# A change to a kernel

A Trainium2 kernel in Tile for eight cores. Each change is traced through the code before it is run; then its result is given, and at the end why.

## The inputs

From the reference program:

~~~python
D_MODEL = 1024
BATCH = 1
SEQ = 512
DEPTH = 1
GRID_W = 64
CTX_LEN = 256
CONV_DIM = D_MODEL
CONV_WIDTH = 31
MLSTM_HEADS = 4
MLSTM_DIM = 2 * D_MODEL
MLSTM_HEAD_DIM = MLSTM_DIM // MLSTM_HEADS
QK_CONV_WIDTH = 5
CHUNK = 128
D_FF = 4 * D_MODEL
N_MOD = 6
EPS = 1e-6
M_INIT = -1e30
IN_SIZES = (CONV_DIM, CONV_DIM, MLSTM_DIM, MLSTM_DIM, MLSTM_DIM, MLSTM_DIM, 4 * MLSTM_HEADS, D_MODEL, D_MODEL)
IN_DIM = sum(IN_SIZES)
IN_SPLITS = tuple(sum(IN_SIZES[:i + 1]) for i in range(len(IN_SIZES) - 1))
kernel_name = 'hybrid_conformer_mlstm_prefix_dit'
_first_inputs = setup_float32
_narrow_inputs = setup_float32
~~~

The reference program's inputs, by name, type and shape, before any split over the cores:

~~~text
x: bfloat16 [1, 512, 1024]
c: bfloat16 [1, 1024]
ctx: bfloat16 [1, 256, 1024]
c_ctx: bfloat16 [1024]
w_mod: bfloat16 [1, 1024, 6144]
b_mod: bfloat16 [1, 6144]
norm1_g: bfloat16 [1, 1024]
w_in: bfloat16 [1, 1024, 12304]
mlstm_gate_b: bfloat16 [1, 16]
qk_conv_w: bfloat16 [1, 5, 4096]
conv_dw_w: bfloat16 [1, 31, 1024]
conv_ln_g: bfloat16 [1, 1024]
conv_ln_b: bfloat16 [1, 1024]
w_conv_out: bfloat16 [1, 1024, 1024]
mlstm_norm_g: bfloat16 [1, 2048]
w_mlstm_out: bfloat16 [1, 2048, 1024]
w_out: bfloat16 [1, 1024, 1024]
norm2_g: bfloat16 [1, 1024]
w_ff1: bfloat16 [1, 1024, 4096]
w_ff2: bfloat16 [1, 4096, 1024]
final_g: bfloat16 [1024]
~~~

## The kernel

This version passes the check below.

~~~python
import concourse.bass as bass
from concourse import mybir
from concourse.libnrt import TRN2_NUM_CORES_PER_NODE as NODE
from concourse.libnrt import PhysicalAddress, get_dma_mask_from_physical, logical_to_physical_core_id
from concourse.replica_groups import get_hbm_peer
BF = mybir.dt.bfloat16
I32 = mybir.dt.int32
POOL = mybir.EngineType.Pool
F32 = mybir.dt.float32
ALU = mybir.AluOpType
ACTF = mybir.ActivationFunctionType
G8 = [list(range(8))]
NEG = -1.0e30
EPS = 1e-6
def input_shard_spec():
    return {
        "w_ff1": (None, None, ("core_a", "core_b", "hbm")),
        "w_ff2": (None, ("core_a", "core_b", "hbm"), None),
    }
def kernel(tc, ins, outs):
    nc = tc.nc
    pid = nc.partition_id()
    hd = pid // 2
    jh = pid % 2
    w_in = ins["w_in"][0, :, :]
    V, S, P = nc.vector, nc.scalar, nc.tensor
    def kview(ap):
        return ap.rearrange("(k p) n -> p k n", p=128)
    sb = tc.tile_pool(name="sb", bufs=1)
    psp = tc.tile_pool(name="ps", bufs=8, space=bass.MemoryType.PSUM)
    with sb as sb, psp as psp, tc.manual_schedule(engines={mybir.EngineType.PE, mybir.EngineType.DVE, mybir.EngineType.Activation, mybir.EngineType.SP, POOL}):
        uid = [0]
        def T(shape, dt=BF, name=None, tag=None):
            uid[0] += 1
            return sb.tile(shape, dt, name=f"{name or 't'}_{uid[0]}", tag=tag or name)
        def PS(shape, dt=F32):
            uid[0] += 1
            return psp.tile(shape, dt, name=f"ps_{uid[0]}", tag="ps")
        dma = nc.sync.dma_start
        def after(ins, on):
            tc.add_manual_dep(ins.ins, on.ins.name, mybir.DependencyInfo(mybir.DependencyClass.Sync, mybir.DependencyReason.DATA), reason="load behind exchange")
        def rsqrt_steps(dst, src, scale, shape, nm):
            v = T(shape, F32, nm + "_v")
            y = T(shape, F32, nm + "_y")
            a = T(shape, F32, nm + "_a")
            V.tensor_scalar(v[:], src, scale, EPS, ALU.mult, ALU.add)
            yield
            vi, yi = v[:].bitcast(I32), y[:].bitcast(I32)
            V.tensor_scalar(yi, vi, -0.5, float(0x5F3759DF), ALU.mult, ALU.add)
            for it in range(2):
                yield
                V.scalar_tensor_tensor(a[:], y[:], -0.5, y[:], ALU.mult, ALU.mult)
                yield
                V.tensor_tensor(a[:], a[:], v[:], ALU.mult)
                yield
                V.scalar_tensor_tensor(dst if it == 1 else y[:], a[:], 1.5, y[:], ALU.add, ALU.mult)
        def rsqrt(dst, src, scale):
            S.activation(dst, src, ACTF.Sqrt, scale=scale, bias=epst[:])
            V.reciprocal(dst, dst)
        def table(func):
            S.activation(warm[:], warm[:], func)
        adma = nc.scalar.dma_start
        rowsA = T([16, 128], BF, "rowsA")
        rowsN = T([16, 128], BF, "rowsN")
        dma(out=rowsA[0:8, :], in_=ins["c"][0, :].rearrange("(k p) -> k p", p=128))
        adma(out=rowsA[8:16, :], in_=ins["c_ctx"][:].rearrange("(k p) -> k p", p=128))
        adma(out=rowsN[0:8, :], in_=ins["norm1_g"][0, :].rearrange("(k p) -> k p", p=128))
        xall = T([128, 6, 1024], BF, "xall")
        xv = ins["x"][0, :, :].rearrange("(i p) n -> p i n", p=128)
        dma(out=xall[:, 2:4, :], in_=xv[:, 0:2, :])
        wm1 = T([128, 8, 256], BF, "wm1")
        dma(out=wm1[:], in_=kview(ins["w_mod"][0, :, bass.ds(pid * 256, 256)]))
        dma(out=rowsN[8:10, :], in_=ins["b_mod"][0, bass.ds(pid * 256, 256)].rearrange("(k p) -> k p", p=128))
        dma(out=xall[:, 4:6, :], in_=xv[:, 2:4, :])
        own = pid * 256
        peer = hd * 512 + (1 - jh) * 256
        wk = T([128, 8, 256], BF, "wk")
        dma(out=wk[:], in_=kview(w_in[:, bass.ds(own + 4096, 256)]))
        wg16 = T([128, 8, 16], BF, "wg16")
        dma(out=wg16[:], in_=kview(w_in[:, 10240:10256]))
        gb16 = T([128, 16], BF, "gb16")
        dma(out=gb16[:], in_=ins["mlstm_gate_b"][0:1, :].to_broadcast([128, 16]))
        rowsQ = T([15, 256], BF, "rowsQ")
        for r0, c0 in ((0, own + 2048), (5, own), (10, peer)):
            dma(out=rowsQ[r0:r0 + 5, :], in_=ins["qk_conv_w"][0, :, bass.ds(c0, 256)])
        ones_bf = T([128, 128], BF, "ones_bf")
        nc.gpsimd.memset(ones_bf[:], 1.0)
        idb = T([128, 128], BF, "idb")
        nc.gpsimd.affine_select(idb[:], ones_bf[:], [[-1, 128]], ALU.is_equal, 0.0, base=0, channel_multiplier=1)
        warm = T([128, 1], F32, "warm")
        V.memset(warm[:], 0.0)
        epst = T([128, 1], F32, "epst")
        V.memset(epst[:], EPS)
        S.activation(warm[:], warm[:], ACTF.Exp)
        rowsB = T([128, 128], BF, "rowsB")
        nc.gpsimd.memset(rowsB[:], 0.0)
        idf = T([128, 128], F32, "idf")
        jf = T([128, 128], F32, "jf")
        onesf = T([128, 128], F32, "onesf")
        triU = T([128, 128], F32, "triU")
        triL = T([128, 128], F32, "triL")
        V.memset(onesf[:], 1.0)
        nc.gpsimd.affine_select(idf[:], onesf[:], [[-1, 128]], ALU.is_equal, 0.0, base=0, channel_multiplier=1)
        LAT = 258
        hT = T([128, 8, 772], BF, "hT")
        V.memset(hT[:, :, 256:258], 0.0)
        V.memset(hT[:, :, 770:772], 0.0)
        kpre = T([128, 2, 774], BF, "kpre")
        V.memset(kpre[:], 0.0)
        zerosf = T([128, 896], BF, "zerosf", tag="D")
        V.memset(zerosf[:], 80.0)
        pwu = PS([128, 512])
        def spin(ps, n):
            for _ in range(n):
                P.matmul(ps, ones_bf[:], kpre[:, 0, 0:512], start=True, stop=True, skip_group_check=True)
        spin(pwu[:], 2)
        pA = PS([128, 16], BF)
        P.transpose(pA[:], rowsA[:], idb[0:16, 0:16])
        spin(pwu[:], 9)
        vc = T([128, 16], F32, "vc")
        V.tensor_copy(vc[:], pA[:])
        ct = T([128, 16], F32, "ct")
        S.activation(ct[:], vc[:], ACTF.Exp, scale=-1.0)
        table(ACTF.Sqrt)
        V.tensor_scalar(ct[:], ct[:], 1.0e30, 1.0, ALU.min, ALU.add)
        V.reciprocal(ct[:], ct[:])
        csil = T([128, 8, 2], BF, "csil")
        V.tensor_tensor(csil[:], ct[:].rearrange("p (v k) -> p k v", v=2), vc[:].rearrange("p (v k) -> p k v", v=2), ALU.mult)
        pA2 = PS([128, 10], BF)
        P.transpose(pA2[:], rowsN[0:10, :], idb[0:10, 0:10])
        pm1 = PS([128, 2, 2])
        for i in range(2):
            for k in range(8):
                P.matmul(pm1[:, i, :], wm1[:, k, i * 128:(i + 1) * 128], csil[:, k, :], start=(k == 0), stop=(k == 7))
        ss = T([128, 6], F32, "ss")
        rr = T([128, 6], F32, "rr")
        dgx = T([128, 6, 128], BF, "dgx")
        def square(i, on_dve):
            junk = T([128, 1024], BF, f"junk{i}", tag=("nM", "mb")[int(on_dve)])
            if on_dve:
                V.scalar_tensor_tensor(junk[:], xall[:, i, :], 1.0, xall[:, i, :], ALU.mult, ALU.mult, accum_out=ss[:, i:i + 1])
            else:
                S.activation(junk[:], xall[:, i, :], ACTF.Square, accum_out=ss[:, i:i + 1])
        def diag(b, n):
            rsqrt(rr[:, b:b + n], ss[:, b:b + n], 1.0 / 1024)
            for i in range(b, b + n):
                V.tensor_scalar(dgx[:, i, :], idb[:], rr[:, i:i + 1], None, ALU.mult)
        square(2, False)
        square(3, True)
        diag(2, 2)
        vA = T([128, 10], F32, "vA")
        V.tensor_copy(vA[:], pA2[:])
        m1s = T([128, 2, 2], F32, "m1s")
        V.tensor_tensor(m1s[:], pm1[:], vA[:, 8:10].unsqueeze(2).to_broadcast([128, 2, 2]), ALU.add)
        m1r = T([128, 8, 4], F32, "m1r")
        with tc.collective(replica_groups=G8, shared_outs=[m1r[:]], sems=1) as cc:
            (rs,) = cc.sems
            cc.remote_dma_broadcast_einops(m1r[:], m1s[:].rearrange("p a b -> p (a b)"), remote_sem=rs, repeat="R p f -> S p R f")
            cc.wait_inc(rs, 16, acquire=[m1r[:]])
        mod1 = cc.last_trigger
        wv = T([128, 8, 256], BF, "wv")
        after(dma(out=wv[:], in_=kview(w_in[:, bass.ds(own + 6144, 256)])), mod1)
        after(dma(out=xall[:, 0:2, :], in_=ins["ctx"][0, :, :].rearrange("(i p) n -> p i n", p=128)), mod1)
        wq = T([128, 8, 512], BF, "wq")
        after(dma(out=wq[:, :, 0:256], in_=kview(w_in[:, bass.ds(own + 2048, 256)])), mod1)
        after(dma(out=wq[:, :, 256:512], in_=kview(w_in[:, bass.ds(peer + 2048, 256)])), mod1)
        wm2 = T([128, 8, 512], BF, "wm2")
        after(dma(out=wm2[:], in_=kview(ins["w_mod"][0, :, bass.ds(2048 + pid * 512, 512)])), mod1)
        dma(out=rowsB[0:31, :], in_=ins["conv_dw_w"][0, :, bass.ds(pid * 128, 128)])
        for r0, nm in ((64, "norm2_g"), (72, "conv_ln_g"), (80, "conv_ln_b")):
            dma(out=rowsB[r0:r0 + 8, :], in_=ins[nm][0, :].rearrange("(k p) -> k p", p=128))
        dma(out=rowsB[88:96, :], in_=ins["final_g"][:].rearrange("(k p) -> k p", p=128))
        dma(out=rowsB[96:98, :], in_=ins["mlstm_norm_g"][0, bass.ds(own, 256)].rearrange("(k p) -> k p", p=128))
        dma(out=rowsB[98:100, :], in_=ins["mlstm_norm_g"][0, bass.ds(peer, 256)].rearrange("(k p) -> k p", p=128))
        dma(out=rowsB[100:104, :], in_=ins["b_mod"][0, bass.ds(2048 + pid * 512, 512)].rearrange("(k p) -> k p", p=128))
        w0 = T([128, 8, 128], BF, "w0")
        w1 = T([128, 8, 128], BF, "w1")
        w7 = T([128, 8, 128], BF, "w7")
        w8 = T([128, 8, 128], BF, "w8")
        wo = T([128, 8, 512], BF, "wo")
        for w_, c0 in ((w1, 1024), (w0, 0)):
            after(dma(out=w_[:], in_=kview(w_in[:, bass.ds(c0 + pid * 128, 128)])), mod1)
        late = []
        late.append(dma(out=wo[:, :, 0:256], in_=kview(w_in[:, bass.ds(own + 8192, 256)])))
        late.append(dma(out=wo[:, :, 256:512], in_=kview(w_in[:, bass.ds(peer + 8192, 256)])))
        for w_, c0 in ((w7, 10256), (w8, 11280)):
            late.append(dma(out=w_[:], in_=kview(w_in[:, bass.ds(c0 + pid * 128, 128)])))
        xo = T([64, 1024], BF, "xo")
        for j in range(2):
            late.append(dma(out=xo[j * 32:(j + 1) * 32, :], in_=ins["x"][0, bass.ds(pid * 32 + j * 256, 32), :]))
        wco = T([128, 8, 1024], BF, "wco")
        late.append(dma(out=wco[:], in_=kview(ins["w_conv_out"][0, :, :])))
        wmo = T([128, 4, 1024], BF, "wmo")
        for i, r0 in enumerate((own, peer)):
            late.append(dma(out=wmo[:, 2 * i:2 * i + 2, :], in_=kview(ins["w_mlstm_out"][0, bass.ds(r0, 256), :])))
        for d_ in late:
            after(d_, mod1)
        nc.gpsimd.affine_select(triU[:], onesf[:], [[1, 128]], ALU.is_ge, 0.0, base=0, channel_multiplier=-1)
        nc.gpsimd.affine_select(triL[:], onesf[:], [[-1, 128]], ALU.is_ge, 0.0, base=0, channel_multiplier=1)
        nc.gpsimd.affine_select(jf[:], onesf[:], [[1, 128]], ALU.is_equal, 0.0, base=-127, channel_multiplier=1)
        mA = m1r[:].rearrange("p r (i v) -> p (r i) v", v=2)
        gsc = T([128, 8, 2], F32, "gsc")
        shf = T([128, 8, 2], F32, "shf")
        def modulate(dst, src, k, v, on_dve):
            if on_dve:
                V.tensor_scalar(dst, src, gsc[:, k, v:v + 1], shf[:, k, v:v + 1], ALU.mult, ALU.add)
            else:
                S.activation(dst, src, ACTF.Identity, bias=shf[:, k, v:v + 1], scale=gsc[:, k, v:v + 1])
        square(4, False)
        square(5, True)
        diag(4, 2)
        V.scalar_tensor_tensor(gsc[:], mA[:, 8:16, :], 1.0, vA[:, 0:8].unsqueeze(2).to_broadcast([128, 8, 2]), ALU.add, ALU.mult)
        V.tensor_copy(shf[:], mA[:, 0:8, :])
        pts = [PS([128, 512]) for _ in range(8)]
        for b in range(2):
            for k in range(8):
                for q in (2 * b, 2 * b + 1):
                    P.matmul(pts[k][:, q * 128:(q + 1) * 128], xall[:, 2 + q, k * 128:(k + 1) * 128], dgx[:, 2 + q, :], start=True, stop=True, skip_group_check=True)
        for k in range(8):
            modulate(hT[:, k, LAT:LAT + 512], pts[k][:], k, 0, k % 2 == 0)
        def ctx_part():
            for kk in range(4):
                pt = PS([128, 2, 256])
                for k in (2 * kk, 2 * kk + 1):
                    for q in range(2):
                        P.matmul(pt[:, k % 2, q * 128:(q + 1) * 128], xall[:, q, k * 128:(k + 1) * 128], dgx[:, q, :], start=True, stop=True, skip_group_check=True)
                for k in (2 * kk, 2 * kk + 1):
                    modulate(hT[:, k, 0:256], pt[:, k % 2, :], k, 1, k % 2 == 1)
        def scol(st):
            return st * 128 if st < 2 else LAT + (st - 2) * 128
        def proj(ps, w, c0, rhs_of):
            for k in range(8):
                P.matmul(ps, w[:, k, c0:c0 + 128], rhs_of(k), start=(k == 0), stop=(k == 7))
        lat = lambda k: hT[:, k, LAT:LAT + 512]
        gt = {}
        def gates():
            gps = PS([128, 6, 16])
            for st in range(6):
                for k in range(8):
                    P.matmul(gps[:, st, :], hT[:, k, scol(st):scol(st) + 128], wg16[:, k, :], start=(k == 0), stop=(k == 7))
            gall = T([128, 6, 16], F32, "gall")
            V.tensor_tensor(gall[:], gps[:], gb16[:].unsqueeze(1).to_broadcast([128, 6, 16]), ALU.add)
            g4 = T([128, 4, 6], F32, "g4")
            V.tensor_copy(g4[:].rearrange("p g s -> p s g").unsqueeze(3), gall[:].rearrange("p s (g h) -> p s g h", h=4)[:, :, :, bass.ds(hd, 1)])
            gi = T([128, 2, 2, 6], F32, "gi")
            V.tensor_copy(gi[:, :, 0, :], g4[:, 0:2, :])
            V.tensor_copy(gi[:, :, 1, 0:2], g4[:, 2:4, 1::-1])
            V.tensor_copy(gi[:, :, 1, 2:6], g4[:, 2:4, 5:1:-1])
            icol, fcol = gi[:, 0, :, :], gi[:, 1, :, :]
            fab = T([128, 2, 6], F32, "fab")
            S.activation(fab[:], fcol, ACTF.Abs)
            S.activation(fab[:], fab[:], ACTF.Exp, scale=-1.0)
            S.activation(fab[:], fab[:], ACTF.Ln, bias=1.0)
            yield
            lf = T([128, 2, 6], F32, "lf")
            V.scalar_tensor_tensor(lf[:], fcol, 0.0, fab[:], ALU.min, ALU.subtract)
            ex = T([128, 2, 6], F32, "ex")
            V.memset(ex[:, :, 0:1], 0.0)
            for d in range(2):
                V.tensor_tensor_scan(ex[:, d, 1:6], onesf[:, 0:5], lf[:, d, 0:5], 0.0, ALU.mult, ALU.add)
            yield
            Fps = PS([128, 2, 6])
            for d in range(2):
                P.matmul(Fps[:, d, :], (triU, triL)[d][:], lf[:, d, :], start=True, stop=False)
                P.matmul(Fps[:, d, :], onesf[:], ex[:, d, :], start=False, stop=True)
            AF = T([128, 2, 2, 12], F32, "AF")
            V.memset(AF[:], 0.0)
            for d in range(2):
                V.tensor_tensor(AF[:, 0, d, 6 * d:6 * d + 6], icol[:, d, :], Fps[:, d, :], ALU.subtract)
                V.tensor_copy(AF[:, 1, d, 6 * d:6 * d + 6], Fps[:, d, :])
            yield
            r12 = T([12, 2, 128], F32, "r12")
            for kd in range(2):
                pr = PS([12, 128])
                P.matmul(pr[:], AF[:, kd, 0, :], idf[:], start=True, stop=False)
                P.matmul(pr[:], AF[:, kd, 1, :], jf[:], start=False, stop=True)
                V.tensor_copy(r12[:, kd, :], pr[:])
            sc12 = T([12, 128], F32, "sc12")
            V.tensor_tensor_scan(sc12[:], r12[:, 0, :], r12[:, 0, :], NEG, ALU.max, ALU.max)
            yield
            ptm = PS([1, 12])
            P.matmul(ptm[:], sc12[:, 127:128], idf[0:12, 0:12], start=True, stop=True)
            crf = T([1, 12], F32, "crf")
            negr = T([1, 5], F32, "negr")
            V.memset(negr[:], NEG)
            V.memset(crf[:], NEG)
            for d in range(2):
                V.tensor_tensor_scan(crf[:, 6 * d + 1:6 * d + 6], ptm[:, 6 * d:6 * d + 5], negr[:], NEG, ALU.max, ALU.max)
            yield
            pcr = PS([12, 1])
            P.matmul(pcr[:], crf[:], onesf[0:1, 0:1], start=True, stop=True)
            crc = T([12, 1], F32, "crc")
            V.tensor_copy(crc[:], pcr[:])
            Mr = T([12, 128], BF, "Mr")
            V.tensor_scalar(Mr[:], sc12[:], crc[:], -1.0, ALU.max, ALU.mult)
            m12 = T([12, 2, 128], F32, "m12")
            V.tensor_tensor(m12[:, 0, :], r12[:, 1, :], Mr[:], ALU.subtract)
            V.tensor_copy(m12[:, 1, :], m12[:, 0, ::-1])
            sel = T([12, 4, 128], BF, "sel")
            selc = T([12, 4], F32, "selc")
            for i in range(2):
                V.tensor_copy(selc[:, i:i + 1], idf[0:12, bass.ds(jh * 2 + (2 + i), 1)])
                V.tensor_copy(selc[:, 2 + i:3 + i], idf[0:12, bass.ds((11 - i) - jh * 2, 1)])
            V.tensor_copy(sel[:], selc[:].unsqueeze(2).to_broadcast([12, 4, 128]))
            yield
            nM = T([128, 2, 256], F32, "nM")
            pb = PS([128, 4, 128])
            for q in range(4):
                P.matmul(pb[:, q, :], sel[:, q, :], Mr[:], start=True, stop=True)
            V.tensor_copy(nM[:, 0, :], pb[:, 0:2, :].rearrange("p a b -> p (a b)"))
            for i in range(2):
                V.tensor_copy(nM[:, 1, i * 128:(i + 1) * 128], pb[:, 2 + i, ::-1])
            pmc = PS([128, 4])
            for d in range(2):
                P.matmul(pmc[:, 2 * d:2 * d + 2], m12[:, d, :], selc[:, 2 * d:2 * d + 2], start=True, stop=True)
            emr = T([128, 4], F32, "emr")
            S.activation(emr[:], pmc[:], ACTF.Exp, scale=-1.0)
            gt["emr"] = emr
            gt["W"] = []
            for d in range(2):
                yield
                D = T([128, 6, 256], F32, f"D{d}", tag=("D", "wm2")[d])
                W = T([128, 6, 256], BF, f"W{d}")
                for st in range(6):
                    pos = st if d == 0 else (1, 0, 5, 4, 3, 2)[st]
                    a_ = AF[:, 0, d, 6 * d + pos:6 * d + pos + 1]
                    if st < 2:
                        V.tensor_scalar(D[:, st, :], nM[:, d, :], a_, None, ALU.add)
                    else:
                        cap = capF if d == 0 else capB
                        V.scalar_tensor_tensor(D[:, st, :], nM[:, d, :], a_,
                                               cap[:, bass.ds(jh * 256 + (384 - 128 * (st - 2)), 256)], ALU.add, ALU.min)
                S.activation(W[:], D[:], ACTF.Exp)
                gt["W"].append(W)
            yield
        gg = gates()
        step = lambda: next(gg, None)
        kTo = T([128, 2, 768], BF, "kTo")
        kTp = T([128, 2, 768], BF, "kTp")
        vto = T([128, 6, 256], BF, "vto")
        vtp = T([128, 6, 256], BF, "vtp")
        def conv_silu(dst, n, wbase, src_of):
            pp = PS([128, 512])
            for m in range(5):
                P.matmul(pp[:, 0:n], dgqk[:, wbase[0], wbase[1] + m, :], src_of(m - 2), start=(m == 0), stop=(m == 4))
            th = T([128, 512], BF, "th", tag=f"th{uid[0] % 3}")
            S.activation(th[:, 0:n], pp[:, 0:n], ACTF.Tanh, scale=0.5)
            return V.scalar_tensor_tensor(dst, th[:, 0:n], 1.0, pp[:, 0:n], ALU.add, ALU.mult)
        def vproj(st):
            pv = PS([128, 256])
            for k in range(8):
                P.matmul(pv[:], hT[:, k, scol(st):scol(st) + 128], wv[:, k, :], start=(k == 0), stop=(k == 7))
            if st % 2:
                V.tensor_copy(vto[:, st, :], pv[:])
            else:
                S.copy(vto[:, st, :], pv[:])
        pls = [PS([128, 512]) for _ in range(2)]
        for k in range(8):
            for c in range(2):
                P.matmul(pls[c][:], wk[:, k, c * 128:(c + 1) * 128], lat(k), start=(k == 0), stop=(k == 7))
        S.copy(kpre[:, 0, 260:772], pls[0][:])
        V.tensor_copy(kpre[:, 1, 260:772], pls[1][:])
        pQ = PS([128, 2, 16], BF)
        for c in range(2):
            P.transpose(pQ[:, c, 0:15], rowsQ[:, c * 128:(c + 1) * 128], idb[0:15, 0:15])
        vQ = T([128, 2, 15], BF, "vQ")
        V.tensor_copy(vQ[:], pQ[:, :, 0:15])
        dgqk = T([128, 2, 16, 128], BF, "dgqk")
        for a, b in ((0, 5), (5, 15)):
            for c in range(2):
                nc.gpsimd.tensor_tensor(dgqk[:, c, a:b, :], idb[:].unsqueeze(1).to_broadcast([128, b - a, 128]),
                                        vQ[:, c, a:b].unsqueeze(2).to_broadcast([128, b - a, 128]), ALU.mult)
        square(0, False)
        square(1, True)
        diag(0, 2)
        for st in (2, 3, 4):
            vproj(st)
        ctx_part()
        vproj(5)
        step()
        hq = T([128, 8, 260], BF, "hq")
        V.tensor_copy(hq[:], hT[:, :, bass.ds(jh * 256 + (LAT - 2), 260)])
        px = PS([128, 2, 256])
        for c in range(2):
            proj(px[:, c, :], wk, c * 128, lambda k: hT[:, k, 0:256])
        V.tensor_copy(kpre[:, :, 2:258], px[:])
        pB = PS([128, 128], BF)
        P.transpose(pB[:], rowsB[:], idb[:])
        vB = T([128, 128], F32, "vB")
        V.tensor_copy(vB[:], pB[:])
        vBb = T([128, 31], BF, "vBb")
        V.tensor_scalar(vBb[:], pB[:, 0:31], 0.5, None, ALU.mult)
        g2c, lng, lnb, fgc = vB[:, 64:72], vB[:, 72:80], vB[:, 80:88], vB[:, 88:96]
        mng = T([128, 4], F32, "mng")
        V.tensor_scalar(mng[:], vB[:, 96:100], 0.5, None, ALU.mult)
        capF = T([128, 896], BF, "capF")
        capB = T([128, 896], BF, "capB")
        nc.gpsimd.affine_select(capF[:], zerosf[:], [[1, 896]], ALU.is_ge, NEG, base=-384, channel_multiplier=-1)
        nc.gpsimd.affine_select(capB[:], zerosf[:], [[-1, 896]], ALU.is_ge, NEG, base=384, channel_multiplier=1)
        step()
        vproj(0)
        step()
        vproj(1)
        pm2 = PS([128, 4])
        for i in range(4):
            for k in range(8):
                P.matmul(pm2[:, i:i + 1], wm2[:, k, i * 128:(i + 1) * 128], csil[:, k, 0:1], start=(k == 0), stop=(k == 7))
        m2s = T([128, 4], F32, "m2s")
        V.tensor_tensor(m2s[:], pm2[:], vB[:, 100:104], ALU.add)
        step()
        for c in range(2):
            conv_silu(kTo[:, c, 256:768], 512, (c, 0), lambda dl: kpre[:, c, 260 + dl:772 + dl])
            conv_silu(kTo[:, c, 0:256], 256, (c, 0), lambda dl: kpre[:, c, 2 + dl:258 + dl])
            step()
        m2r = T([128, 8, 4], F32, "m2r")
        vtf, ktf = vtp[:].rearrange("p a b -> p (a b)"), kTp[:].rearrange("p a b -> p (a b)")
        with tc.collective(replica_groups=G8, shared_outs=[vtf, ktf, m2r[:]], sems=3) as cc:
            cc.remote_dma_broadcast_einops(m2r[:], m2s[:], remote_sem=cc.sems[2], repeat="R p f -> S p R f")
            for i, (d_, s_) in enumerate(((vtf, vto), (ktf, kTo))):
                for arm in tc.SwitchCoreId([POOL], n=NODE):
                    pr_ = get_hbm_peer(arm.pa)
                    cc.remote_dma(d_, s_[:].rearrange("p a b -> p (a b)"), remote_sem=cc.sems[i],
                                  pid=pr_.peer_pid, routing_id=pr_.peer_routing_id, dma_engine_mask=pr_.peer_dma_mask)
            cc.wait_inc(cc.sems[2], 16, acquire=[m2r[:]])
            cc.wait_inc(cc.sems[0], 16, acquire=[vtf])
            cc.wait_inc(cc.sems[1], 16, acquire=[ktf])
        dg31 = T([128, 31, 128], BF, "dg31")
        nc.gpsimd.tensor_tensor(dg31[:], idb[:].unsqueeze(1).to_broadcast([128, 31, 128]),
                                vBb[:, 0:31].unsqueeze(2).to_broadcast([128, 31, 128]), ALU.mult)
        wouts = [T([128, 4, 1024], BF, f"wout{i}", tag=("xall", "wq")[i]) for i in range(2)]
        wf1 = T([128, 8, 512], BF, "wf1", tag="wm2")
        wf2 = T([128, 4, 1024], BF, "wf2", tag="dgqk")
        qpre = T([128, 4, 260], BF, "qpre")
        qT = T([128, 4, 256], BF, "qT")
        for c in range(4):
            pq = PS([128, 260])
            proj(pq[:], wq, c * 128, lambda k: hq[:, k, :])
            S.copy(qpre[:, c, :], pq[:])
            if c == 1:
                step()
            if c == 2:
                step()
        step()
        for c in range(4):
            qi = conv_silu(qT[:, c, :], 256, (c % 2, 5 + 5 * (c // 2)), lambda dl: qpre[:, c, 2 + dl:258 + dl])
        for d_, s_ in ((wouts[0], ins["w_out"][0, 0:512, :]), (wouts[1], ins["w_out"][0, 512:1024, :]),
                       (wf1, ins["w_ff1"][0, :, :]), (wf2, ins["w_ff2"][0, :, :])):
            after(dma(out=d_[:], in_=kview(s_)), qi)
        mB = m2r[:].rearrange("p r f -> p (r f)")
        ga1 = T([128, 8], F32, "ga1")
        V.tensor_scalar(ga1[:], mB[:, 0:8], 0.5, None, ALU.mult)
        sh2 = T([128, 8], BF, "sh2")
        V.tensor_copy(sh2[:], mB[:, 8:16])
        G2 = T([128, 8], F32, "G2")
        V.scalar_tensor_tensor(G2[:], mB[:, 16:24], 1.0, g2c, ALU.add, ALU.mult)
        dg1 = T([128, 8, 128], BF, "row1_dg", tag="kpre")
        for k in range(8):
            nc.gpsimd.tensor_scalar(dg1[:, k, :], idb[:], ga1[:, k:k + 1], None, ALU.mult)
        def bc8(ap):
            return ap.unsqueeze(2).to_broadcast([128, 8, 64])
        def bt(ap):
            return ap.unsqueeze(1).to_broadcast([128, 8, 64])
        def colsum(src):
            ps = PS([128, 64])
            for k in range(8):
                P.matmul(ps[:], ones_bf[:], src(k), start=(k == 0), stop=(k == 7))
            return ps
        Wt, emr = gt["W"], gt["emr"]
        p1 = PS([128, 512])
        proj(p1[:], w1, 0, lat)
        t1 = T([128, 512], BF, "t1")
        S.activation(t1[:], p1[:], ACTF.Tanh, scale=0.5)
        sc = T([128, 6, 256], BF, "sc")
        GW = Wt
        for st in range(6):
            pS = PS([128, 256])
            for c in range(4):
                kk = (kTo if c < 2 else kTp)[:, c % 2, st * 128:(st + 1) * 128]
                P.matmul(pS[:], kk, qT[:, c, :], start=(c == 0), stop=(c == 3))
            S.activation(sc[:, st, :], pS[:], ACTF.Copy, scale=0.25 * 512 ** -0.5)
            if st % 2:
                for d in range(2):
                    V.tensor_tensor(GW[d][:, st - 1:st + 1, :], sc[:, st - 1:st + 1, :], Wt[d][:, st - 1:st + 1, :], ALU.mult)
        p0 = PS([128, 512])
        proj(p0[:], w0, 0, lat)
        u = T([128, 8, 64], BF, "u")
        V.scalar_tensor_tensor(u[:].rearrange("p a b -> p (a b)"), t1[:], 1.0, p0[:], ALU.add, ALU.mult)
        pden = PS([128, 4])
        for j in range(4):
            for st in range(6):
                P.matmul(pden[:, j:j + 1], GW[j // 2][:, st, (j % 2) * 128:(j % 2 + 1) * 128], ones_bf[:, 0:1], start=(st == 0), stop=(st == 5))
        dn = T([128, 4], F32, "dn")
        V.tensor_copy(dn[:], pden[:])
        V.scalar_tensor_tensor(dn[:], dn[:], -1.0, dn[:], ALU.mult, ALU.max)
        V.tensor_tensor(dn[:], dn[:], emr[:], ALU.max)
        V.reciprocal(dn[:], dn[:])
        dgr = T([128, 4, 128], BF, "dgr")
        for j in range(4):
            V.tensor_scalar(dgr[:, j, :], idb[:], dn[:, j:j + 1], None, ALU.mult)
        o1 = T([128, 4, 256], BF, "o1")
        def oproj(c):
            po = PS([128, 256])
            proj(po[:], wo, c * 128, lambda k: hq[:, k, 2:258])
            S.activation(o1[:, c, :], po[:], ACTF.Tanh, scale=0.5)
        def oscale(c):
            V.tensor_scalar(o1[:, c, :], o1[:, c, :], 1.0, mng[:, c:c + 1], ALU.add, ALU.mult)
        oproj(0)
        oproj(1)
        prd = PS([128, 512])
        P.matmul(prd[:], ones_bf[:], dgr[:].rearrange("p a b -> p (a b)"), start=True, stop=True)
        rd = T([128, 2, 256], BF, "rd")
        S.copy(rd[:, 0, :], prd[:, 0:256])
        V.tensor_copy(rd[:, 1, :], prd[:, 256:512])
        Pm = GW[0]
        for g in range(3):
            sl = slice(2 * g, 2 * g + 2)
            for d in range(2):
                V.tensor_tensor(GW[d][:, sl, :], GW[d][:, sl, :], rd[:, d, :].unsqueeze(1).to_broadcast([128, 2, 256]), ALU.mult)
            V.tensor_tensor(Pm[:, sl, :], GW[0][:, sl, :], GW[1][:, sl, :], ALU.add)
        oscale(0)
        oscale(1)
        pc = PS([128, 8, 64])
        taps = [0] + [x for x in range(-15, 16) if x != 0]
        for n, dl in enumerate(taps):
            x0, x1_ = max(0, -dl), 64 - max(0, dl)
            P.matmul(pc[:, :, x0:x1_], dg31[:, dl + 15, :], u[:, :, x0 + dl:x1_ + dl], start=(n == 0), stop=(n == 30), skip_group_check=True)
        ea_s = T([128, 8, 2, 32], BF, "ea_s")
        eb_s = T([128, 8, 2, 2, 32], BF, "eb_s")
        def halves(ps):
            for j in range(2):
                yield j, ps[:, j * 256:(j + 1) * 256].rearrange("p (s t) -> p s t", s=8)
        pxo = PS([128, 8, 64], BF)
        for k in range(8):
            P.transpose(pxo[:, k, :], xo[:, k * 128:(k + 1) * 128], idb[0:64, 0:64])
        row1 = T([128, 1024], BF, "row1", tag="qpre")
        for i in range(2):
            pr = PS([128, 512])
            P.matmul(pr[:], ones_bf[:], dg1[:, 4 * i:4 * i + 4, :].rearrange("p a b -> p (a b)"), start=True, stop=True)
            S.copy(row1[:, i * 512:(i + 1) * 512], pr[:])
        def fold_wout(lo, hi):
            for i in range(lo, hi):
                w_ = wouts[i // 4][:, i % 4, :]
                V.tensor_tensor(w_, w_, row1[:], ALU.mult)
        for j, src in halves(pc[:].rearrange("p a b -> p (a b)")):
            if j:
                V.tensor_copy(ea_s[:, :, j, :], src)
            else:
                S.copy(ea_s[:, :, j, :], src)
        xoT = T([128, 8, 64], F32, "xoT")
        S.copy(xoT[:], pxo[:])
        fold_wout(0, 4)
        ea = T([128, 8, 64], BF, "ea")
        eb = T([128, 8, 2, 64], BF, "eb")
        ebf = eb[:].rearrange("p r c t -> p r (c t)")
        with tc.collective(replica_groups=G8, shared_outs=[ea[:]], sems=1) as cc:
            cc.remote_dma_broadcast_einops(ea[:], ea_s[:].rearrange("p s j t -> p s (j t)"), remote_sem=cc.sems[0], rearrange="R p S f -> S p R f")
            cc.wait_inc(cc.sems[0], 16, acquire=[ea[:]])
        sq = T([128, 4, 256], BF, "sq")
        hm = T([128, 4, 256], BF, "hm")
        phs = [PS([128, 256]) for _ in range(4)]
        for e in range(4):
            vv = vto if e < 2 else vtp
            for st in range(6):
                P.matmul(phs[e][:], vv[:, st, (e % 2) * 128:(e % 2 + 1) * 128], Pm[:, st, :], start=(st == 0), stop=(st == 5))
        for e in range(4):
            S.activation(sq[:, e, :], phs[e][:], ACTF.Square)
        for e in range(2):
            V.tensor_tensor(hm[:, e, :], o1[:, e, :], phs[e][:], ALU.mult)
        oproj(2)
        pmu = colsum(lambda k: ea[:, k, :])
        mu = T([128, 64], F32, "mu")
        V.tensor_scalar(mu[:], pmu[:], 1.0 / 1024, None, ALU.mult)
        xc = T([128, 8, 64], F32, "xc")
        V.tensor_tensor(xc[:], ea[:], bt(mu[:]), ALU.subtract)
        xsq = T([128, 8, 64], BF, "rms_sq")
        S.activation(xsq[:], xc[:], ACTF.Square)
        pss = PS([128, 2])
        for j in range(2):
            for e in range(4):
                P.matmul(pss[:, j:j + 1], sq[:, e, j * 128:(j + 1) * 128], ones_bf[:, 0:1], start=(e == 0), stop=(e == 3))
        oproj(3)
        pvr = colsum(lambda k: xsq[:, k, :])
        oscale(2)
        V.tensor_tensor(hm[:, 2, :], o1[:, 2, :], phs[2][:], ALU.mult)
        rhc = T([128, 2], F32, "rhc")
        rln = T([128, 64], F32, "rln")
        g1 = rsqrt_steps(rhc[:], pss[:], 1.0 / 512, [128, 2], "rhs")
        g2 = rsqrt_steps(rln[:], pvr[:], 1.0 / 1024, [128, 64], "rs")
        next(g1)
        next(g1)
        for _ in range(8):
            next(g2, None)
            next(g1, None)
        zc = T([128, 8, 64], BF, "zc")
        tcv = T([128, 8, 64], BF, "tcv")
        ycin = T([128, 8, 64], BF, "ycin")
        nc.gpsimd.tensor_tensor(xc[:], xc[:], bt(rln[:]), ALU.mult)
        nc.gpsimd.tensor_tensor(xc[:], xc[:], bc8(lng), ALU.mult)
        nc.gpsimd.tensor_tensor(zc[:], xc[:], bc8(lnb), ALU.add)
        oscale(3)
        V.tensor_tensor(hm[:, 3, :], o1[:, 3, :], phs[3][:], ALU.mult)
        dgh = T([128, 2, 128], BF, "dgh")
        for j in range(2):
            V.tensor_scalar(dgh[:, j, :], idb[:], rhc[:, j:j + 1], None, ALU.mult)
        for n, w in ((0, w7), (1, w8)):
            pp = PS([128, 512])
            proj(pp[:], w, 0, lat)
            for j, src in halves(pp[:]):
                S.activation(eb_s[:, :, n, j, :], src, ACTF.Tanh, scale=0.5)
        prh = PS([128, 256])
        P.matmul(prh[:], ones_bf[:], dgh[:].rearrange("p a b -> p (a b)"), start=True, stop=True)
        rh = T([128, 256], BF, "rh")
        S.copy(rh[:], prh[:])
        S.activation(tcv[:], zc[:], ACTF.Tanh, scale=0.5)
        table(ACTF.Sqrt)
        with tc.collective(replica_groups=G8, shared_outs=[ebf], sems=1) as cc:
            cc.remote_dma_broadcast_einops(ebf, eb_s[:].rearrange("p s c j t -> p s (c j t)"), remote_sem=cc.sems[0], rearrange="R p S f -> S p R f")
            cc.wait_inc(cc.sems[0], 16, acquire=[ebf])
        e6r = T([128, 2, 8, 256], BF, "e6r", tag="hT")
        V.scalar_tensor_tensor(ycin[:], tcv[:], 1.0, zc[:], ALU.add, ALU.mult)
        e3s, e3r = [], []
        for g in range(2):
            e3s.append(T([128, 8, 4, 32], BF, f"e3s{g}", tag=("w0", "w1")[g]))
            e3r.append(T([128, 8, 128], BF, f"e3r{g}", tag=("wk", "dg31")[g]))
        for o in range(8):
            pm_ = PS([128, 256])
            for e in range(4):
                P.matmul(pm_[:], wmo[:, e, o * 128:(o + 1) * 128], hm[:, e, :], start=(e == 0), stop=(e == 3))
            V.tensor_tensor(e3s[o // 4][:, :, o % 4, :], pm_[:].rearrange("p (s t) -> p s t", s=8), rh[:].rearrange("p (s t) -> p s t", s=8), ALU.mult)
        with tc.collective(replica_groups=G8, shared_outs=[r[:] for r in e3r], sems=2) as cc:
            for g in range(2):
                cc.remote_dma_broadcast_einops(e3r[g][:], e3s[g][:].rearrange("p s o t -> p s (o t)"), remote_sem=cc.sems[g], rearrange="R p S f -> S p R f")
            for g in range(2):
                cc.wait_inc(cc.sems[g], 16, acquire=[e3r[g][:]])
        fold_wout(4, 8)
        pyc = PS([128, 8, 64])
        for o in range(8):
            for k in range(8):
                P.matmul(pyc[:, o, :], wco[:, k, o * 128:(o + 1) * 128], ycin[:, k, :], start=(k == 0), stop=(k == 7))
        pbi = PS([128, 4])
        fbias = T([128, 4], F32, "fbias")
        for f in range(4):
            for k in range(8):
                P.matmul(pbi[:, f:f + 1], wf1[:, k, f * 128:(f + 1) * 128], sh2[:, k:k + 1], start=(k == 0), stop=(k == 7))
        t7 = T([128, 8, 64], BF, "t7", tag="th2")
        V.tensor_scalar(t7[:], eb[:, :, 0, :], 0.5, 0.5, ALU.mult, ALU.add)
        yA = T([128, 8, 64], BF, "yA", tag="nM")
        V.tensor_tensor(yA[:], t7[:], pyc[:], ALU.mult)
        t8 = T([128, 8, 64], BF, "t8", tag="t1")
        V.tensor_scalar(t8[:], eb[:, :, 1, :], 1.0, None, ALU.add)
        V.tensor_copy(fbias[:], pbi[:])
        pys = [PS([128, 4, 64]) for _ in range(2)]
        for o in range(8):
            for k in range(8):
                P.matmul(pys[o // 4][:, o % 4, :], wouts[k // 4][:, k % 4, o * 128:(o + 1) * 128], yA[:, k, :], start=(o % 4 == 0 and k == 0), stop=False, skip_group_check=True)
        yB = T([128, 8, 64], BF, "yB")
        for g in range(2):
            e3v = e3r[g][:].rearrange("p (h j) f -> p h j f", h=4)
            pym = PS([128, 2, 4, 32])
            for h in range(4):
                P.matmul(pym[:].rearrange("p j o t -> p j (o t)"), idb[:], e3v[:, h, :, :], start=(h == 0), stop=(h == 3))
            V.tensor_tensor(yB[:, 4 * g:4 * g + 4, :].rearrange("p o (j t) -> p j o t", j=2), pym[:],
                            t8[:, 4 * g:4 * g + 4, :].rearrange("p o (j t) -> p j o t", j=2), ALU.mult)
        x1 = T([128, 8, 64], F32, "x1t")
        s2 = T([128, 8, 64], BF, "rms_sq")
        pr2 = PS([128, 64])
        x1g = T([128, 8, 64], F32, "x1g", tag="mb")
        for g in range(2):
            gs = slice(4 * g, 4 * g + 4)
            for o in range(4 * g, 4 * g + 4):
                for k in range(8):
                    P.matmul(pys[g][:, o % 4, :], wouts[k // 4][:, k % 4, o * 128:(o + 1) * 128], yB[:, k, :], start=False, stop=(k == 7), skip_group_check=True)
            V.tensor_tensor(x1[:, gs, :], pys[g][:], xoT[:, gs, :], ALU.add)
            S.activation(s2[:, gs, :], x1[:, gs, :], ACTF.Square)
            V.tensor_tensor(x1g[:, gs, :], x1[:, gs, :], G2[:, gs].unsqueeze(2).to_broadcast([128, 4, 64]), ALU.mult)
        for k in range(8):
            P.matmul(pr2[:], ones_bf[:], s2[:, k, :], start=(k == 0), stop=(k == 7))
        r2 = T([128, 64], F32, "r2")
        rsqrt(r2[:], pr2[:], 1.0 / 1024)
        h2r, h2s = [], []
        for c in range(4):
            h_ = T([128, 2, 64], BF, f"h2s{c}")
            V.tensor_tensor(h_[:], x1g[:, 2 * c:2 * c + 2, :], r2[:].unsqueeze(1).to_broadcast([128, 2, 64]), ALU.mult)
            h2s.append(h_)
            h2r.append(T([128, 8, 128], BF, f"h2r{c}", tag=("kTo", "kTp", "vto", "vtp")[c]))
        with tc.collective(replica_groups=G8, shared_outs=[r[:] for r in h2r], sems=4) as cc:
            for c in range(4):
                cc.remote_dma_broadcast_einops(h2r[c][:], h2s[c][:].rearrange("p k t -> p (k t)"), remote_sem=cc.sems[c], repeat="R p f -> S p R f")
            for c in range(4):
                cc.wait_inc(cc.sems[c], 16, acquire=[h2r[c][:]])
        V.memset(e6r[:], 0.0)
        pw = PS([128, 512])
        for i in range(11):
            P.matmul(pw[:], s2[:, 0:2, :].rearrange("p k t -> p (k t)"), wco[:, i % 8, 0:512], start=True, stop=True)
        fa = T([128, 4, 512], BF, "fa", tag="wv")
        pfs = [PS([128, 512]) for _ in range(4)]
        for k, f in [(k, f) for k in range(5) for f in range(4)] + [(k, f) for f in range(4) for k in range(5, 8)]:
            P.matmul(pfs[f][:], wf1[:, k, f * 128:(f + 1) * 128], h2r[k // 2][:, :, (k % 2) * 64:(k % 2 + 1) * 64], start=(k == 0), stop=(k == 7))
        for f in range(4):
            rl = T([128, 512], BF, f"rl{f}", tag=("t1", "u", "th0", "th1")[f])
            S.activation(rl[:], pfs[f][:], ACTF.Relu, bias=fbias[:, f:f + 1])
            V.tensor_tensor(fa[:, f, :], rl[:], rl[:], ALU.mult)
        fav = fa[:].rearrange("p f (r j t) -> p f j r t", j=2, t=32)
        e5r = [[T([128, 8, 128], BF, f"e5r{j}{g}", tag=("sel", "qT", "wq", "sq")[2 * j + g]) for g in range(2)] for j in range(2)]
        with tc.collective(replica_groups=G8, shared_outs=[r[:] for e in e5r for r in e] + [e6r[:, 0, :, :], e6r[:, 1, :, :]], sems=6) as cc:
            def ff2(j):
                for g in range(2):
                    s_ = T([128, 8, 4, 32], BF, f"e5s{j}{g}", tag=("w0", "w1", "w7", "w8")[2 * j + g])
                    for h in range(2):
                        pz = PS([128, 2, 8, 32])
                        for q in range(2):
                            dt_ = 4 * g + 2 * h + q
                            for f in range(4):
                                P.matmul(pz[:, q, :, :], wf2[:, f, dt_ * 128:(dt_ + 1) * 128], fav[:, f, j, :, :], start=(f == 0), stop=(f == 3))
                        for q in range(2):
                            dt_ = 4 * g + 2 * h + q
                            if q:
                                V.tensor_scalar(s_[:, :, 2 * h + q, :], pz[:, q, :, :], mB[:, 24 + dt_:25 + dt_], None, ALU.mult)
                            else:
                                S.activation(s_[:, :, 2 * h + q, :], pz[:, q, :, :], ACTF.Copy, scale=mB[:, 24 + dt_:25 + dt_])
                    cc.remote_dma_broadcast_einops(e5r[j][g][:], s_[:].rearrange("p s q t -> p s (q t)"), remote_sem=cc.sems[2 * j + g], rearrange="R p S f -> S p R f")
            def final(j):
                pfo = PS([128, 8, 32])
                for g in range(2):
                    for r in range(8):
                        P.matmul(pfo[:, 4 * g:4 * g + 4, :].rearrange("p a b -> p (a b)"), idb[:], e5r[j][g][:, r, :], start=(r == 0), stop=(r == 7))
                x2 = T([128, 8, 32], F32, f"x2t{j}", tag=("xc", "dgr")[j])
                V.tensor_tensor(x2[:], pfo[:], x1[:, :, j * 32:(j + 1) * 32], ALU.add)
                s3 = T([128, 8, 32], BF, f"s3{j}")
                S.activation(s3[:], x2[:], ACTF.Square)
                oT = T([128, 2, 4, 32], BF, f"oT{j}")
                V.tensor_tensor(oT[:].rearrange("p a q t -> p q a t"), x2[:].rearrange("p (q a) t -> p q a t", q=4),
                                fgc.rearrange("p (q a) -> p q a", q=4).unsqueeze(3).to_broadcast([128, 4, 2, 32]), ALU.mult)
                ps3 = PS([128, 1])
                for q in range(4):
                    for k in range(8):
                        P.matmul(ps3[q * 32:q * 32 + 32, :], s3[:, k, :], ones_bf[:, 0:1], start=(k == 0), stop=(k == 7))
                pot = PS([128, 2, 128], BF)
                for a in range(2):
                    P.transpose(pot[:, a, :], oT[:, a, :, :].rearrange("p q t -> p (q t)"), idb[:])
                r3 = T([128, 1], F32, f"r3{j}")
                rsqrt(r3[:], ps3[:], 1.0 / 1024)
                e6s = T([128, 256], BF, f"e6s{j}")
                V.tensor_scalar(e6s[:], pot[:].rearrange("p a d -> p (a d)"), r3[:], None, ALU.mult)
                for arm in tc.SwitchCoreId([POOL], n=2 * NODE):
                    base = arm.logical - arm.logical % 8
                    phys = [logical_to_physical_core_id(base + r, arm.node_id_4) for r in range(8)]
                    mask = [get_dma_mask_from_physical(p_, phys[0]) for p_ in phys]
                    rank = arm.logical % 8
                    pa = PhysicalAddress.from_phys(phys[0])
                    cc.remote_dma(e6r[:, j, rank, :], e6s[:], remote_sem=cc.sems[4 + j], pid=pa.pnc, routing_id=pa.rid, dma_engine_mask=mask[rank])
                    if rank == 0:
                        cc.wait_inc(cc.sems[4 + j], sum(bin(m).count("1") for m in mask), acquire=[e6r[:, j, :, :]])
                for q in range(4):
                    ov = outs[0][0, j * 256:(j + 1) * 256, q * 256:(q + 1) * 256].rearrange("(r t) d -> t r d", t=32)
                    (adma if q % 2 and j else dma)(out=ov, in_=e6r[q * 32:(q + 1) * 32, j, :, :])
            ff2(0)
            ff2(1)
            for j in range(2):
                for g in range(2):
                    cc.wait_inc(cc.sems[2 * j + g], 16, acquire=[e5r[j][g][:]])
            for j in range(2):
                final(j)
~~~

## The check

Each version is built for the chip and then run in the instruction-level simulator with its race detector on. The run must end, and the outputs must be finite and agree with the reference within bounds. A version can fail by a data race, a semaphore race, a deadlock, NaN or inf, wrong values, a read of memory that it has not written, or a refusal by the build. The simulator fills memory that was never written with NaN and refuses most reads of bytes that still belong to an earlier tile. Tile gives a tile its slot at its first write; tiles of one tag take their slots in the order in which the code first writes them, while other ready work may be reordered; a deadlock over slots is found when the kernel is built.

## Change 1, to the kernel above

~~~diff
--- before.py
+++ after.py
@@ -436,16 +436,9 @@
             pq = PS([128, 260])
             proj(pq[:], wq, c * 128, lambda k: hq[:, k, :])
             S.copy(qpre[:, c, :], pq[:])
-            if c == 1:
-                step()
-            if c == 2:
-                step()
         step()
         for c in range(4):
             qi = conv_silu(qT[:, c, :], 256, (c % 2, 5 + 5 * (c // 2)), lambda dl: qpre[:, c, 2 + dl:258 + dl])
-        for d_, s_ in ((wouts[0], ins["w_out"][0, 0:512, :]), (wouts[1], ins["w_out"][0, 512:1024, :]),
-                       (wf1, ins["w_ff1"][0, :, :]), (wf2, ins["w_ff2"][0, :, :])):
-            after(dma(out=d_[:], in_=kview(s_)), qi)
         mB = m2r[:].rearrange("p r f -> p (r f)")
         ga1 = T([128, 8], F32, "ga1")
         V.tensor_scalar(ga1[:], mB[:, 0:8], 0.5, None, ALU.mult)
@@ -465,26 +458,41 @@
             for k in range(8):
                 P.matmul(ps[:], ones_bf[:], src(k), start=(k == 0), stop=(k == 7))
             return ps
-        Wt, emr = gt["W"], gt["emr"]
         p1 = PS([128, 512])
         proj(p1[:], w1, 0, lat)
         t1 = T([128, 512], BF, "t1")
         S.activation(t1[:], p1[:], ACTF.Tanh, scale=0.5)
         sc = T([128, 6, 256], BF, "sc")
-        GW = Wt
         for st in range(6):
             pS = PS([128, 256])
             for c in range(4):
                 kk = (kTo if c < 2 else kTp)[:, c % 2, st * 128:(st + 1) * 128]
                 P.matmul(pS[:], kk, qT[:, c, :], start=(c == 0), stop=(c == 3))
             S.activation(sc[:, st, :], pS[:], ACTF.Copy, scale=0.25 * 512 ** -0.5)
-            if st % 2:
-                for d in range(2):
-                    V.tensor_tensor(GW[d][:, st - 1:st + 1, :], sc[:, st - 1:st + 1, :], Wt[d][:, st - 1:st + 1, :], ALU.mult)
+            if st == 1:
+                step()
+            if st == 4:
+                step()
+        for d_, s_ in ((wouts[0], ins["w_out"][0, 0:512, :]), (wouts[1], ins["w_out"][0, 512:1024, :]),
+                       (wf1, ins["w_ff1"][0, :, :]), (wf2, ins["w_ff2"][0, :, :])):
+            after(dma(out=d_[:], in_=kview(s_)), qi)
+        GW, emr = gt["W"], gt["emr"]
+        for d in range(2):
+            for st in (0, 2, 4):
+                V.tensor_tensor(GW[d][:, st:st + 2, :], sc[:, st:st + 2, :], GW[d][:, st:st + 2, :], ALU.mult)
         p0 = PS([128, 512])
         proj(p0[:], w0, 0, lat)
         u = T([128, 8, 64], BF, "u")
         V.scalar_tensor_tensor(u[:].rearrange("p a b -> p (a b)"), t1[:], 1.0, p0[:], ALU.add, ALU.mult)
+        o1 = T([128, 4, 256], BF, "o1")
+        def oproj(c):
+            po = PS([128, 256])
+            proj(po[:], wo, c * 128, lambda k: hq[:, k, 2:258])
+            S.activation(o1[:, c, :], po[:], ACTF.Tanh, scale=0.5)
+        def oscale(c):
+            V.tensor_scalar(o1[:, c, :], o1[:, c, :], 1.0, mng[:, c:c + 1], ALU.add, ALU.mult)
+        oproj(0)
+        oproj(1)
         pden = PS([128, 4])
         for j in range(4):
             for st in range(6):
@@ -497,38 +505,6 @@
         dgr = T([128, 4, 128], BF, "dgr")
         for j in range(4):
             V.tensor_scalar(dgr[:, j, :], idb[:], dn[:, j:j + 1], None, ALU.mult)
-        o1 = T([128, 4, 256], BF, "o1")
-        def oproj(c):
-            po = PS([128, 256])
-            proj(po[:], wo, c * 128, lambda k: hq[:, k, 2:258])
-            S.activation(o1[:, c, :], po[:], ACTF.Tanh, scale=0.5)
-        def oscale(c):
-            V.tensor_scalar(o1[:, c, :], o1[:, c, :], 1.0, mng[:, c:c + 1], ALU.add, ALU.mult)
-        oproj(0)
-        oproj(1)
-        prd = PS([128, 512])
-        P.matmul(prd[:], ones_bf[:], dgr[:].rearrange("p a b -> p (a b)"), start=True, stop=True)
-        rd = T([128, 2, 256], BF, "rd")
-        S.copy(rd[:, 0, :], prd[:, 0:256])
-        V.tensor_copy(rd[:, 1, :], prd[:, 256:512])
-        Pm = GW[0]
-        for g in range(3):
-            sl = slice(2 * g, 2 * g + 2)
-            for d in range(2):
-                V.tensor_tensor(GW[d][:, sl, :], GW[d][:, sl, :], rd[:, d, :].unsqueeze(1).to_broadcast([128, 2, 256]), ALU.mult)
-            V.tensor_tensor(Pm[:, sl, :], GW[0][:, sl, :], GW[1][:, sl, :], ALU.add)
-        oscale(0)
-        oscale(1)
-        pc = PS([128, 8, 64])
-        taps = [0] + [x for x in range(-15, 16) if x != 0]
-        for n, dl in enumerate(taps):
-            x0, x1_ = max(0, -dl), 64 - max(0, dl)
-            P.matmul(pc[:, :, x0:x1_], dg31[:, dl + 15, :], u[:, :, x0 + dl:x1_ + dl], start=(n == 0), stop=(n == 30), skip_group_check=True)
-        ea_s = T([128, 8, 2, 32], BF, "ea_s")
-        eb_s = T([128, 8, 2, 2, 32], BF, "eb_s")
-        def halves(ps):
-            for j in range(2):
-                yield j, ps[:, j * 256:(j + 1) * 256].rearrange("p (s t) -> p s t", s=8)
         pxo = PS([128, 8, 64], BF)
         for k in range(8):
             P.transpose(pxo[:, k, :], xo[:, k * 128:(k + 1) * 128], idb[0:64, 0:64])
@@ -541,14 +517,39 @@
             for i in range(lo, hi):
                 w_ = wouts[i // 4][:, i % 4, :]
                 V.tensor_tensor(w_, w_, row1[:], ALU.mult)
+        xoT = T([128, 8, 64], F32, "xoT")
+        S.copy(xoT[:], pxo[:])
+        pc = PS([128, 8, 64])
+        taps = [0] + [x for x in range(-15, 16) if x != 0]
+        for n, dl in enumerate(taps):
+            x0, x1_ = max(0, -dl), 64 - max(0, dl)
+            P.matmul(pc[:, :, x0:x1_], dg31[:, dl + 15, :], u[:, :, x0 + dl:x1_ + dl], start=(n == 0), stop=(n == 30), skip_group_check=True)
+            if n == 8:
+                prd = PS([128, 512])
+                P.matmul(prd[:], ones_bf[:], dgr[:].rearrange("p a b -> p (a b)"), start=True, stop=True)
+        rd = T([128, 2, 256], BF, "rd")
+        S.copy(rd[:, 0, :], prd[:, 0:256])
+        V.tensor_copy(rd[:, 1, :], prd[:, 256:512])
+        Pm = GW[0]
+        for g in range(3):
+            sl = slice(2 * g, 2 * g + 2)
+            for d in range(2):
+                V.tensor_tensor(GW[d][:, sl, :], GW[d][:, sl, :], rd[:, d, :].unsqueeze(1).to_broadcast([128, 2, 256]), ALU.mult)
+            V.tensor_tensor(Pm[:, sl, :], GW[0][:, sl, :], GW[1][:, sl, :], ALU.add)
+        oscale(0)
+        oscale(1)
+        fold_wout(0, 3)
+        ea_s = T([128, 8, 2, 32], BF, "ea_s")
+        eb_s = T([128, 8, 2, 2, 32], BF, "eb_s")
+        def halves(ps):
+            for j in range(2):
+                yield j, ps[:, j * 256:(j + 1) * 256].rearrange("p (s t) -> p s t", s=8)
         for j, src in halves(pc[:].rearrange("p a b -> p (a b)")):
             if j:
                 V.tensor_copy(ea_s[:, :, j, :], src)
             else:
                 S.copy(ea_s[:, :, j, :], src)
-        xoT = T([128, 8, 64], F32, "xoT")
-        S.copy(xoT[:], pxo[:])
-        fold_wout(0, 4)
+        fold_wout(3, 8)
         ea = T([128, 8, 64], BF, "ea")
         eb = T([128, 8, 2, 64], BF, "eb")
         ebf = eb[:].rearrange("p r c t -> p r (c t)")
@@ -632,23 +633,16 @@
                 cc.remote_dma_broadcast_einops(e3r[g][:], e3s[g][:].rearrange("p s o t -> p s (o t)"), remote_sem=cc.sems[g], rearrange="R p S f -> S p R f")
             for g in range(2):
                 cc.wait_inc(cc.sems[g], 16, acquire=[e3r[g][:]])
-        fold_wout(4, 8)
         pyc = PS([128, 8, 64])
         for o in range(8):
             for k in range(8):
                 P.matmul(pyc[:, o, :], wco[:, k, o * 128:(o + 1) * 128], ycin[:, k, :], start=(k == 0), stop=(k == 7))
-        pbi = PS([128, 4])
-        fbias = T([128, 4], F32, "fbias")
-        for f in range(4):
-            for k in range(8):
-                P.matmul(pbi[:, f:f + 1], wf1[:, k, f * 128:(f + 1) * 128], sh2[:, k:k + 1], start=(k == 0), stop=(k == 7))
         t7 = T([128, 8, 64], BF, "t7", tag="th2")
         V.tensor_scalar(t7[:], eb[:, :, 0, :], 0.5, 0.5, ALU.mult, ALU.add)
         yA = T([128, 8, 64], BF, "yA", tag="nM")
         V.tensor_tensor(yA[:], t7[:], pyc[:], ALU.mult)
         t8 = T([128, 8, 64], BF, "t8", tag="t1")
         V.tensor_scalar(t8[:], eb[:, :, 1, :], 1.0, None, ALU.add)
-        V.tensor_copy(fbias[:], pbi[:])
         pys = [PS([128, 4, 64]) for _ in range(2)]
         for o in range(8):
             for k in range(8):
@@ -689,8 +683,14 @@
             for c in range(4):
                 cc.wait_inc(cc.sems[c], 16, acquire=[h2r[c][:]])
         V.memset(e6r[:], 0.0)
+        pbi = PS([128, 4])
+        fbias = T([128, 4], F32, "fbias")
+        for f in range(4):
+            for k in range(8):
+                P.matmul(pbi[:, f:f + 1], wf1[:, k, f * 128:(f + 1) * 128], sh2[:, k:k + 1], start=(k == 0), stop=(k == 7))
+        V.tensor_copy(fbias[:], pbi[:])
         pw = PS([128, 512])
-        for i in range(11):
+        for i in range(8):
             P.matmul(pw[:], s2[:, 0:2, :].rearrange("p k t -> p (k t)"), wco[:, i % 8, 0:512], start=True, stop=True)
         fa = T([128, 4, 512], BF, "fa", tag="wv")
         pfs = [PS([128, 512]) for _ in range(4)]
~~~

### Trace

1. The hunks, in diff order.
 - q loop: the `step()` calls at `c == 1` and `c == 2` go. The four weight loads (`wouts`, `wf1`, `wf2`; tags `xall`, `wq`, `wm2`, `dgqk`) leave this place.
 - Score loop: steps come at `st == 1` and `st == 4`. The loads come after the loop. `Wt` disappears and `GW` is multiplied in place after the loop.
 - `o1`, `oproj`, `oscale` and two `oproj` calls move before `pden`.
 - `prd`, `rd`, `Pm` and the taps move after `pxo`/`row1`; `prd` is issued inside the tap loop at `n == 8`.
 - `xoT` moves earlier; the folds become 0–3 and 3–8, both before the `ea` collective.
 - `fold_wout(4, 8)` and the `pbi`/`fbias` block leave their place. `pbi` now follows `V.memset(e6r[:], 0.0)`, and the `pw` loop is 8 trips.

2. Is the generator advanced far enough before `gt["W"]` is read? The yields of `gates()` follow `fab`, `ex`, `AF`, `sc12`, `crf` and `sel` (six), then come one per `d` before its `D`/`W`, then a last one: nine. Unchanged calls: after `vproj(5)`, after the caps, after `vproj(0)`, after `m2s`, and two in the k loop, six in all. Call 7, after the q loop, emits `nM`, `pb`, `pmc`, `emr` and `gt["W"] = []`. Call 8 at `st == 1` emits `D0`, `W0`; call 9 at `st == 4` emits `D1`, `W1`. `GW, emr = gt["W"], gt["emr"]` comes after the loop, so the list has two entries. The count matches.

3. Tag `wm2` with one slot: `wm2`, then `D1` (6·256·4 = 6144 bytes), then `wf1` (8192 bytes). Does `wf1` take the slot ahead of `D1`? `D1` is first written in call 9, inside the score loop, and the `wf1` load stands after that loop. Code order is still `D1`, then `wf1`. Left at its old place the load would have preceded `D1`; the move avoids that. The load waits for the Exp that reads `D1`, and that Exp depends on no SP load issued later.

4. The other load tags. `wouts[0]` reuses `xall`, last read by `ctx_part`; `wouts[1]` reuses `wq`, last read by the four `proj(pq...)`; `wf2` reuses `dgqk`, last read by the q convolutions. All these precede the loads in code. `qi` is the last conv's Vector instruction, still bound when `after(..., qi)` runs.

5. The `th` tag depends on `uid[0] % 3`. Call 8 of the old order and the others now fall at other points, so the residues of the q convolutions shift. Each conv adds two to `uid`, so neighbours get different tags; the fourth meets the first's and waits for its `scalar_tensor_tensor`. The names th0, th1, th2 all already exist through `rl` and `t7`, at 1024 bytes, so no space is added.

6. Score loop, run by hand. st=0: `pS` gets four matmuls, ACT copies to `sc[:,0]`. st=1 likewise, then Vector writes six `D0` slices and ACT runs Exp into `W0`. st=2, 3, 4 fill `sc`; `D1`/`W1` follow; st=5 ends. Can ACT waiting on `D0` stall a cycle? Vector's `D0` needs `nM`, `AF` and `capF`, all produced earlier; its earlier conv work needs only earlier PE and ACT work. PE may run short of slots behind an unread `pS`, but ACT resumes after `D0`. No edge returns.

7. In-place product: `V.tensor_tensor(GW[d][:, st:st + 2, :], sc[...], GW[d][:, st:st + 2, :], ALU.mult)` for st 0, 2, 4 covers six slices per direction, each once. The earlier code had `GW = Wt`, the same tiles, so the values agree. `pden` reads after these in code, and Tile orders the cross-engine read.

8. `prd` inside the taps: does its `start=True` clear the partial `pc`? `pc` is [128, 8, 64] fp32, 2048 bytes, a whole bank; `prd` is its own pool tile of 2048 bytes, another bank. The Trainium skill's PSUM page states that a first matmul clears bits only in the bank containing its output. `pc` was begun by tap 0 with full width, so bits are set everywhere. Trip n=8 issues tap 8 and then `prd`; n=9 to 30 continue, stop at n=30.

9. Does that PE wait on `dgr` close a cycle? `dgr` needs `dn`, which needs `pden` and `emr`; PE issued `pden` before `pxo`. Vector reaches `dgr` after `GW` products and `u`, which needs `p0`, also earlier on PE. ACT between has tanh of `o1`, `row1` and `xoT`, all from earlier PE output. Slots: `p0`, both `po`, `pden`, `pxo`, two `pr`, `pc` and `prd` are nine allocations over eight slots. `p0` is released by `u`, ahead of the `dgr` chain, and the two `po` by ACT. PE can obtain every slot without `prd` itself.

10. Folds. `row1` is written by ACT before `fold_wout(0, 3)` in code and reuses `qpre`, last read by the convs. `range(0,3)` and `range(3,8)` cover 0 to 7 once each; index 3 is `wouts[0][:, 3]`, 4 to 7 are `wouts[1]`. First use is the `pys` matmuls, later. Vector waiting for these loads before `hm` depends only on SP loads gated by `qi` and slot releases, none of which needs a later Vector step; `ea_s` is written before the second fold, so the exchange is not held by it.

11. Moved names: `oproj`, `oscale`, `halves`, `fold_wout`, `xoT` and `rd` are each defined before first use; `mng` and `dgr` too. `dgr` slot reuse by `x2t1` and `dg31` by `e3r1` come far later.

12. `pbi` after the h2 collective: reads `wf1` and `sh2`, both unshared at that time, and `V.tensor_copy(fbias[:], pbi[:])` precedes the Relu using `fbias`. Each column f uses its own start over finished columns only, so clearing bits harms no open sum. Vector's `e6r` memset before it waits only for `hT` readers, long done on PE. `pw` with eight trips is never read.

13. Semaphores: no collective, wait value or remote transfer changes; Pool order is untouched.

14. Weighing: no fault was found. The riskiest change is the slot order on `wm2`, closed by the loads standing after the `st == 4` step; next is `prd` amid `pc`, closed by separate banks. A pass is the forecast, with the residual risk in slot waits.

Verdict before the run: it passes the check (chance of passing: 93 in 100).

### Result

The version passed the check.

## Why change 1 passed

A near version deadlocked:

~~~text
concourse.bass_interp.DeadlockException: Deadlock detected!
Tile D1_159_1099 (needed by I-1101, InstTensorScalarPtr from kernel.py::328) is waiting for a slot of tag 'wm2' of pool 'sb' (bufs=1); all of that tag's slots are held by wf1_125_935.
If the tiles on a line above must be live at the same time, raise bufs= for their tag or give some of them another tag.
Core 0, ins I-1102, InstTensorScalarPtr from kernel.py::328 deadlocked waiting for instruction I-1101, InstTensorScalarPtr from kernel.py::328 to start in instruction I-1102
[cut]
~~~

From that version to this one:

~~~diff
--- before.py
+++ after.py
@@ -440,7 +440,4 @@
         for c in range(4):
             qi = conv_silu(qT[:, c, :], 256, (c % 2, 5 + 5 * (c // 2)), lambda dl: qpre[:, c, 2 + dl:258 + dl])
-        for d_, s_ in ((wouts[0], ins["w_out"][0, 0:512, :]), (wouts[1], ins["w_out"][0, 512:1024, :]),
-                       (wf1, ins["w_ff1"][0, :, :]), (wf2, ins["w_ff2"][0, :, :])):
-            after(dma(out=d_[:], in_=kview(s_)), qi)
         mB = m2r[:].rearrange("p r f -> p (r f)")
         ga1 = T([128, 8], F32, "ga1")
@@ -477,4 +474,7 @@
             if st == 4:
                 step()
+        for d_, s_ in ((wouts[0], ins["w_out"][0, 0:512, :]), (wouts[1], ins["w_out"][0, 512:1024, :]),
+                       (wf1, ins["w_ff1"][0, :, :]), (wf2, ins["w_ff2"][0, :, :])):
+            after(dma(out=d_[:], in_=kview(s_)), qi)
         GW, emr = gt["W"], gt["emr"]
         for d in range(2):
~~~

The easiest break is the single slot of tag `wm2` in pool `sb` (`bufs=1`), shared in turn by `wm2`, `D1` and `wf1`. By the settled Tile rule, a tile takes its slot at its first write, and tiles of one tag are first written in code order. Change 1 pushes the last generator call, which writes `D1`, to `if st == 4:` in the score loop.

The near version had the same late call but still issued `after(dma(out=d_[:], in_=kview(s_)), qi)` straight after the q convolutions. `wf1` was then written first. The message shows this: `D1_159_1099` waits for `wm2`, whose only slot is "held by wf1_125_935". The readers of `wf1` (the `pbi` and `pfs` matmuls) stand much later in PE's order, behind the `pden` matmuls, which need `W1` and hence `D1`, so the slot could never free.

In this version the loads stand after the score loop, so the order is `wm2`, `D1`, `wf1`. The `wf1` load waits for the `wm2` tag's earlier users, ending with the Exp that reads `D1`, and for `qi`, and none of these waits for `wf1`. The starting kernel was protected differently: all nine `step()` calls ended before the loads.

The other risk, `prd` issued amid the `pc` taps, holds because each fills a 2048-byte bank of its own, and `first_mm` clears bits only in its output's bank (skill page on PSUM).

On a chip. No chip run of this version is shown, and a pass in the simulator leaves that open.

The trace in hindsight. The forecast was right. Step 3 decided it: it named the `wm2` order and stated that loads left at the old place would have preceded `D1`, exactly what the near version's message reports. Step 2's recount holds: nine yields, six earlier calls, call 7 after the q loop, calls 8 and 9 at `st == 1` and `st == 4`. The pass settles, for the simulator, the PE wait on `dgr` in step 9, the shifted `th` tags of step 5, and the later `pbi` and earlier folds of steps 10 and 12. No step rested on left-out lines.

To carry over. When a generator step that first writes a tile is moved later, list every tile sharing its tag in a `bufs=1` pool, and check that the load of the next tile of that tag still stands after that step in the code.
